# Adaptive-modulation projection moved from the Vector engine to accumulating TensorE matmuls, with its stream handshake rewired

A Trainium2 kernel in raw Bass, reviewed for correctness before it was run.

## The reference

~~~python
import math
import jax, jax.numpy as jnp
from jax import lax
import numpy as np
D_MODEL = 1024
BATCH = 1
SEQ = 512
DEPTH = 2
SSM_EXPAND = 2
SSM_D_INNER = SSM_EXPAND * D_MODEL
SSM_HEAD_DIM = 64
SSM_HEADS = SSM_D_INNER // SSM_HEAD_DIM
SSM_GROUPS = 4
SSM_STATE = 128
SSM_CONV = 4
SSM_CHUNK = 128
SSM_CONV_DIM = SSM_D_INNER + 2 * SSM_GROUPS * SSM_STATE
DIFF_HEADS = 8
DIFF_HEAD_DIM = 64
DIFF_QK_WIDTH = DIFF_HEADS * 2 * DIFF_HEAD_DIM
DIFF_V_WIDTH = DIFF_HEADS * 2 * DIFF_HEAD_DIM
ATTN_BLOCK = 128
ROPE_THETA = 10000.0
D_FF = 4 * D_MODEL
N_ADA = 6
EPS = 1e-5
IN_PROJ_WIDTHS = (SSM_D_INNER, SSM_CONV_DIM, SSM_HEADS, DIFF_QK_WIDTH, DIFF_QK_WIDTH, DIFF_V_WIDTH, D_MODEL, D_MODEL)
IN_PROJ_WIDTH = sum(IN_PROJ_WIDTHS)
kernel_name = "hybrid_ssd_diffattn_gated_block"
def split_cols(t, widths):
    idx = []
    acc = 0
    for w in widths[:-1]:
        acc += w
        idx.append(acc)
    return jnp.split(t, idx, axis=-1)
def rms_norm(x, gain):
    xf = x.astype(jnp.float32)
    y = xf * lax.rsqrt(jnp.mean(xf * xf, axis=-1, keepdims=True) + EPS)
    return (y * gain.astype(jnp.float32)).astype(x.dtype)
def lambda_init_fn(layer_idx):
    return 0.8 - 0.6 * math.exp(-0.3 * layer_idx)
def rope_tables(seq, dim):
    inv = 1.0 / (ROPE_THETA ** (jnp.arange(0, dim, 2, dtype=jnp.float32) / dim))
    ang = jnp.arange(seq, dtype=jnp.float32)[:, None] * inv[None, :]
    return jnp.cos(ang), jnp.sin(ang)
def apply_rope(t, cos, sin):
    half = t.shape[-1] // 2
    cos = cos[None, :, None, None, :]
    sin = sin[None, :, None, None, :]
    tf = t.astype(jnp.float32)
    t1, t2 = tf[..., :half], tf[..., half:]
    return jnp.concatenate([t1 * cos - t2 * sin, t2 * cos + t1 * sin], axis=-1).astype(t.dtype)
def causal_dwconv(x, w, b):
    k = w.shape[0]
    y = lax.conv_general_dilated(
        x, w[:, None, :].astype(x.dtype), window_strides=(1,), padding=[(k - 1, 0)],
        dimension_numbers=("NWC", "WIO", "NWC"), feature_group_count=x.shape[-1])
    return y + b.astype(x.dtype)
def ssd_chunked(xh, dt, a, bm, cm):
    bsz, s, h, p = xh.shape
    g, n = bm.shape[-2], bm.shape[-1]
    r = h // g
    nc, l = s // SSM_CHUNK, SSM_CHUNK
    X = (xh * dt[..., None]).reshape(bsz, nc, l, g, r, p)
    a_step = (dt * a).reshape(bsz, nc, l, g, r)
    Bc = bm.reshape(bsz, nc, l, g, n)
    Cc = cm.reshape(bsz, nc, l, g, n)
    a_cum = jnp.cumsum(a_step, axis=2)
    causal = jnp.tril(jnp.ones((l, l), dtype=bool))[None, None, :, :, None, None]
    seg = a_cum[:, :, :, None] - a_cum[:, :, None, :]
    decay = jnp.exp(jnp.where(causal, seg, -jnp.inf))
    cb = jnp.einsum("bclgn,bcsgn->bclsg", Cc, Bc)
    y_diag = jnp.einsum("bclsgr,bcsgrp->bclgrp", cb[..., None] * decay, X)
    decay_to_end = jnp.exp(a_cum[:, :, -1:] - a_cum)
    states = jnp.einsum("bclgn,bclgrp->bcgrpn", Bc, X * decay_to_end[..., None])
    chunk_decay = jnp.exp(a_cum[:, :, -1])
    def step(hstate, inp):
        s_c, d_c = inp
        return hstate * d_c[..., None, None] + s_c, hstate
    h0 = jnp.zeros((bsz, g, r, p, n), dtype=X.dtype)
    _, prev = lax.scan(step, h0, (jnp.moveaxis(states, 1, 0), jnp.moveaxis(chunk_decay, 1, 0)))
    prev = jnp.moveaxis(prev, 0, 1)
    y_off = jnp.einsum("bclgn,bcgrpn->bclgrp", Cc, prev) * jnp.exp(a_cum)[..., None]
    return (y_diag + y_off).reshape(bsz, s, h, p)
def mamba2_branch(z, xbc, dt_raw, conv_w, conv_b, dt_bias, a_log, d_skip, norm_g):
    bsz, s, _ = z.shape
    xbc = jax.nn.silu(causal_dwconv(xbc, conv_w, conv_b))
    xs, bm, cm = split_cols(xbc, (SSM_D_INNER, SSM_GROUPS * SSM_STATE, SSM_GROUPS * SSM_STATE))
    xh = xs.reshape(bsz, s, SSM_HEADS, SSM_HEAD_DIM).astype(jnp.float32)
    bm = bm.reshape(bsz, s, SSM_GROUPS, SSM_STATE).astype(jnp.float32)
    cm = cm.reshape(bsz, s, SSM_GROUPS, SSM_STATE).astype(jnp.float32)
    dt = jax.nn.softplus(dt_raw.astype(jnp.float32) + dt_bias.astype(jnp.float32))
    a = -jnp.exp(a_log.astype(jnp.float32))
    y = ssd_chunked(xh, dt, a, bm, cm) + d_skip.astype(jnp.float32)[:, None] * xh
    y = y.reshape(bsz, s, SSM_D_INNER) * jax.nn.silu(z.astype(jnp.float32))
    yg = y.reshape(bsz, s, SSM_GROUPS, SSM_D_INNER // SSM_GROUPS)
    yg = yg * lax.rsqrt(jnp.mean(yg * yg, axis=-1, keepdims=True) + EPS)
    y = yg.reshape(bsz, s, SSM_D_INNER) * norm_g.astype(jnp.float32)
    return y.astype(z.dtype)
def diff_attention_branch(q, k, v, cos, sin, lam_q1, lam_k1, lam_q2, lam_k2, subln_g, lambda_init):
    bsz, s, _ = q.shape
    h, d = DIFF_HEADS, DIFF_HEAD_DIM
    nb = s // ATTN_BLOCK
    q = apply_rope(q.reshape(bsz, s, h, 2, d), cos, sin)
    k = apply_rope(k.reshape(bsz, s, h, 2, d), cos, sin)
    v = v.reshape(bsz, s, h, 2 * d)
    lam = (jnp.exp(jnp.sum(lam_q1.astype(jnp.float32) * lam_k1.astype(jnp.float32)))
           - jnp.exp(jnp.sum(lam_q2.astype(jnp.float32) * lam_k2.astype(jnp.float32)))
           + lambda_init)
    qb = q.reshape(bsz, nb, ATTN_BLOCK, h, 2, d).transpose(1, 0, 3, 4, 2, 5)
    kt = k.transpose(0, 2, 3, 1, 4)
    vt = v.transpose(0, 2, 1, 3)
    key_pos = jnp.arange(s)
    scale = d ** -0.5
    def block(args):
        q_blk, start = args
        sc = jnp.einsum("bhiqd,bhikd->bhiqk", q_blk, kt).astype(jnp.float32) * scale
        q_pos = start + jnp.arange(ATTN_BLOCK)
        mask = key_pos[None, :] <= q_pos[:, None]
        pr = jax.nn.softmax(jnp.where(mask, sc, -jnp.inf), axis=-1)
        attn = pr[:, :, 0] - lam * pr[:, :, 1]
        return jnp.einsum("bhqk,bhkv->bhqv", attn.astype(vt.dtype), vt)
    starts = jnp.arange(nb) * ATTN_BLOCK
    o = lax.map(block, (qb, starts))
    o = o.transpose(1, 0, 3, 2, 4).reshape(bsz, s, h, 2 * d)
    o = rms_norm(o, subln_g) * (1.0 - lambda_init)
    return o.reshape(bsz, s, h * 2 * d)
def setup_inputs(seed: int = 0) -> dict:
    key = jax.random.key(seed)
    ks = jax.random.split(key, 32)
    f32 = jnp.float32
    L = DEPTH
    def nrm(k, shape, scale):
        return jax.random.normal(k, shape, f32) * scale
    u_dt = jax.random.uniform(ks[10], (L, SSM_HEADS), f32)
    dt0 = jnp.exp(u_dt * (math.log(0.1) - math.log(0.001)) + math.log(0.001))
    dt_bias = dt0 + jnp.log(-jnp.expm1(-dt0))
    a0 = jax.random.uniform(ks[11], (L, SSM_HEADS), f32, 1.0, 16.0)
    return {
        "x": nrm(ks[0], (BATCH, SEQ, D_MODEL), 1.0),
        "c": nrm(ks[1], (BATCH, D_MODEL), 1.0),
        "w_ada": nrm(ks[2], (L, D_MODEL, N_ADA * D_MODEL), 0.5 * D_MODEL ** -0.5),
        "b_ada": nrm(ks[3], (L, N_ADA * D_MODEL), 0.02),
        "norm1_g": 1.0 + nrm(ks[4], (L, D_MODEL), 0.05),
        "w_in": nrm(ks[5], (L, D_MODEL, IN_PROJ_WIDTH), D_MODEL ** -0.5),
        "conv_w": nrm(ks[6], (L, SSM_CONV, SSM_CONV_DIM), SSM_CONV ** -0.5),
        "conv_b": nrm(ks[7], (L, SSM_CONV_DIM), 0.02),
        "dt_bias": dt_bias,
        "a_log": jnp.log(a0),
        "d_skip": 1.0 + nrm(ks[12], (L, SSM_HEADS), 0.1),
        "ssm_norm_g": 1.0 + nrm(ks[13], (L, SSM_D_INNER), 0.05),
        "lam_q1": nrm(ks[14], (L, DIFF_HEAD_DIM), 0.1),
        "lam_k1": nrm(ks[15], (L, DIFF_HEAD_DIM), 0.1),
        "lam_q2": nrm(ks[16], (L, DIFF_HEAD_DIM), 0.1),
        "lam_k2": nrm(ks[17], (L, DIFF_HEAD_DIM), 0.1),
        "subln_g": 1.0 + nrm(ks[18], (L, 2 * DIFF_HEAD_DIM), 0.05),
        "w_ssm_out": nrm(ks[19], (L, SSM_D_INNER, D_MODEL), SSM_D_INNER ** -0.5),
        "w_attn_out": nrm(ks[20], (L, DIFF_V_WIDTH, D_MODEL), DIFF_V_WIDTH ** -0.5),
        "w_out": nrm(ks[21], (L, D_MODEL, D_MODEL), D_MODEL ** -0.5),
        "norm2_g": 1.0 + nrm(ks[22], (L, D_MODEL), 0.05),
        "w_ff1": nrm(ks[23], (L, D_MODEL, D_FF), D_MODEL ** -0.5),
        "w_ff2": nrm(ks[24], (L, D_FF, D_MODEL), D_FF ** -0.5),
        "final_g": 1.0 + nrm(ks[25], (D_MODEL,), 0.05),
    }
def reference(x, c, w_ada, b_ada, norm1_g, w_in, conv_w, conv_b, dt_bias, a_log, d_skip,
              ssm_norm_g, lam_q1, lam_k1, lam_q2, lam_k2, subln_g, w_ssm_out, w_attn_out,
              w_out, norm2_g, w_ff1, w_ff2, final_g):
    s = x.shape[1]
    cos, sin = rope_tables(s, DIFF_HEAD_DIM)
    c_act = jax.nn.silu(c)
    for l in range(DEPTH):
        ada = c_act @ w_ada[l] + b_ada[l]
        sh1, sc1, g1, sh2, sc2, g2 = jnp.split(ada, N_ADA, axis=-1)
        h = rms_norm(x, norm1_g[l]) * (1.0 + sc1[:, None]) + sh1[:, None]
        proj = h @ w_in[l]
        z, xbc, dt_raw, q, k, v, gate_s, gate_a = split_cols(proj, IN_PROJ_WIDTHS)
        y_ssm = mamba2_branch(z, xbc, dt_raw, conv_w[l], conv_b[l], dt_bias[l], a_log[l],
                              d_skip[l], ssm_norm_g[l]) @ w_ssm_out[l]
        y_att = diff_attention_branch(q, k, v, cos, sin, lam_q1[l], lam_k1[l], lam_q2[l],
                                      lam_k2[l], subln_g[l], lambda_init_fn(l)) @ w_attn_out[l]
        mixed = jax.nn.sigmoid(gate_s) * y_ssm + jax.nn.sigmoid(gate_a) * y_att
        x = x + g1[:, None] * (mixed @ w_out[l])
        h = rms_norm(x, norm2_g[l]) * (1.0 + sc2[:, None]) + sh2[:, None]
        u = jnp.square(jax.nn.relu(h @ w_ff1[l]))
        x = x + g2[:, None] * (u @ w_ff2[l])
    return rms_norm(x, final_g)
_drawn_inputs = setup_inputs
def setup_inputs(seed=0):
    import zlib
    import numpy as np
    out = dict(_drawn_inputs(seed))
    spreads = {}
    factors = {'norm1_g': 2.825,
     'conv_b': 8.0,
     'd_skip': 22.428,
     'ssm_norm_g': 4.93,
     'lam_q1': 3.178,
     'lam_k1': 3.831,
     'lam_q2': 3.069,
     'lam_k2': 4.256,
     'subln_g': 6.879}
    for name, (base, spread) in spreads.items():
        noise = np.random.default_rng([zlib.crc32(name.encode()), seed]).standard_normal(out[name].shape)
        drawn = base * np.exp(spread * noise) if base else spread * noise
        out[name] = __import__('jax').numpy.asarray(drawn.astype(out[name].dtype))
    for name, factor in factors.items():
        out[name] = (out[name] * factor).astype(out[name].dtype)
    return out
~~~

## The kernel before

This version passed the check below.

Parts that the change does not touch are left out, as marked.

~~~python
from contextlib import ExitStack
import numpy as np
import concourse.bass as bass
from concourse import mybir
F32 = mybir.dt.float32
F32R = mybir.dt.float32r
ALU = mybir.AluOpType
ACT = mybir.ActivationFunctionType
AX_X = mybir.AxisListType.X
P = 128
DEPTH, D, S = 2, 1024, 512
KB = D // P
TB = S // P
DI = 2 * D
GROUPS, STATE, HD = 4, 128, 64
HEADS = DI // HD
HG = HEADS // GROUPS
GW = DI // GROUPS
AH, AD = 8, 64
FF = 4 * D
CONV = 4
CONV_BLOCKS = (DI + 2 * GROUPS * STATE) // P
EPS = 1e-5
UW = 256
N_BC, N_XS, N_GATE, N_ZS, N_QKV, N_AO, N_WO, N_FF = 4, 8, 8, 16, 12, 4, 4, 32
U_BC = 0
U_XS = U_BC + N_BC
U_GATE = U_XS + N_XS
U_ZS = U_GATE + N_GATE
U_QKV = U_ZS + N_ZS
U_AO = U_QKV + N_QKV
U_WO = U_AO + N_AO
U_FF = U_WO + N_WO
UNITS = U_FF + N_FF
ADA = 6 * D // UW
PIECES = ADA + UNITS
ADA_H, PIECES_H, UNITS_H = ADA // 2, PIECES // 2, UNITS // 2
C_N1, C_CW, C_CB = 0, 8, 8 + CONV * CONV_BLOCKS
C_DSK = C_CB + CONV_BLOCKS
C_SNG = C_DSK + HEADS
C_SUB = C_SNG + DI // P
C_LAM = C_SUB + 1
C_BADA = C_LAM + 4 * AD
C_N2 = C_BADA + 6 * KB
C_DTB = C_N2 + KB
C_ALOG = C_DTB + 1
C_LI = C_ALOG + 1
C_OML = C_LI + 1
NPAR = C_OML + 1
K_C, K_FG, K_ID = 0, KB, 2 * KB
K_TRI, K_NEG = K_ID + P, K_ID + 2 * P
K_SEL = K_NEG + P
NCON = K_SEL + HEADS
NORM = {"sq": 8, "sq_used": 8, "ss": 1, "ms": 1, "rs": 1, "pre": 8, "h_hi": 8, "h_lo": 8, "bank0": 1, "bank1": 1}
PHASES = [
# ... lines 56 to 69 left out
PAIRS = AH // 2
ATT = [(pair, h, j) for pair in range(PAIRS) for h in range(2) for j in range(TB)]
TOTAL, BASE = {}, {}
# ... lines 73 to 76 left out
PER = {phase: signals for phase, _, signals in PHASES}
class Step:
# ... lines 79 to 90 left out
    def end(self):
        for name, k in self.seen.items():
            assert k == PER[self.phase][name], (self.phase, name, k)
def wait(eng, sem, value):
    eng.wait_ge(sem, value)
def build(nc, stream, dtw, params, consts, ropes, xT, xsave, out):
    ctx = ExitStack()
    with ctx:
        at = [nc.sbuf_base + (-nc.sbuf_base) % 32]
        fence = ctx.enter_context(nc.sbuf_tensor("fence", [P, 212000 // 4], F32))
# ... lines 101 to 111 left out
        w_hi = place("w_hi", [P, 2, KB, UW], F32R, r_hi)
        w_lo = place("w_lo", [P, 2, KB, UW], F32R, r_lo)
        h_hi = place("h_hi", [P, KB, S], F32R, region(K16))
        h_lo = place("h_lo", [P, KB, S], F32R, region(K16))
# ... lines 116 to 123 left out
        x = place("x", [P, KB, S], F32, r_a + K16)
        r_g = region(2 * K16)
        gates = place("gates", [P, 2 * KB, S], F32, r_g)
        gate_s, gate_a = gates[:, 0:KB], gates[:, KB:2 * KB]
        sq = place("sq", [P, 2, S], F32, r_op)
        ss = place("ss", [P, S], F32, r_op + 2 * T2)
        pre = place("pre", [P, 2, S], F32, r_op + 3 * T2)
        conv = place("conv", [P, 4, S], F32, r_op)
        ctanh = place("ctanh", [P, 4, S], F32, r_op + 4 * T2)
        xsf = place("xsf", [P, 4, S], F32, r_op + 8 * T2)
        bg = place("bg", [P, S], F32, r_op)
        cg = place("cg", [P, S], F32, r_op + T2)
        b_tok = place("b_tok", [P, TB, STATE], F32, r_op + 2 * T2)
        cbm = place("cbm", [P, TB, P], F32, r_op + 3 * T2)
        decayed = place("decayed", [P, 2, TB, P], F32, r_op + 4 * T2)
        xdt = place("xdt", [P, TB, GW], F32, r_op + 6 * T2)
        xd = place("xd", [P, TB - 1, GW], F32, r_op + 10 * T2)
        state = place("state", [P, 2, GW], F32, r_op + 13 * T2)
        y_off = place("y_off", [P, GW], F32, r_op + 15 * T2)
        ada_acc = place("ada_acc", [P, 2, UW], F32, r_g)
        dtw_raw = place("dtw_raw", [P, KB, P], F32, r_g + T2)
        dtw_hi = place("dtw_hi", [P, KB, P], F32R, r_g + 3 * T2)
        dtw_lo = place("dtw_lo", [P, KB, P], F32R, r_g + 5 * T2)
        dt_x = place("dt_x", [HEADS, S], F32, r_g + 7 * T2)
        dt_e = place("dt_e", [HEADS, S], F32, r_g + 8 * T2)
        dt_s = place("dt_s", [HEADS, S], F32, r_g + 9 * T2)
        dt_s2 = place("dt_s2", [HEADS, S], F32, r_g + 10 * T2)
        dt_p = place("dt_p", [HEADS, S], F32, r_g + 11 * T2)
        dt_one = place("dt_one", [HEADS, S], F32, r_g + 12 * T2)
        dt_cum = place("dt_cum", [HEADS, S], F32, r_g + 13 * T2)
        dt_rows = place("dt_rows", [3 * HEADS, S], F32, r_g + 14 * T2)
        qT = place("qT", [P, 2, 2, S], F32, r_a)
        kT = place("kT", [P, 2, 2, S], F32, r_a + 4 * T2)
        v_tok = place("v_tok", [P, 2, TB, UW], F32, r_a + 8 * T2)
        swap = place("swap", [P, 2, S], F32, r_a + 12 * T2)
        qc = place("qc", [P, S], F32, r_a + 14 * T2)
        probs = place("probs", [P, 2, 2, S], F32, r_g)
        probsT = place("probsT", [P, 2, S], F32, r_g + 4 * T2)
        o_n = place("o_n", [P, TB, P], F32, r_g + 6 * T2)
        relu = place("relu", [P, 4, S], F32, r_g)
        usq = place("usq", [P, 2, S], F32, r_g + 4 * T2)
        y_out = place("y_out", [P, KB, S], F32, r_g + K16)
        r_z = region(3 * T2)
        zt = place("zt", [P, 2, UW], F32, r_z)
        zh = place("zh", [P, 2, UW], F32, r_z + T2)
        yn = place("yn", [P, TB, P], F32, r_z + 2 * T2)
        seg = place("seg", [P, 2, TB, P], F32, r_z)
# ... lines 171 to 177 left out
        first = small("first", 2 + 3 * KB)
        ones, cact, g1h = first[:, 0:2], first[:, 2:2 + 2 * KB], first[:, 2 + 2 * KB:2 + 3 * KB]
        ada = small("ada", 6 * KB)
        ada_v = ada[:, :].rearrange("p (a k) -> p a k", a=6)
# ... lines 182 to 193 left out
        ms, rs, y_ms, y_rs, half,\
            mxs, mxn, den, rden = (smalls[:, 4 * n:4 * n + 4] for n in range(9))
        assert at[0] <= nc.sbuf_usable_end, (at[0], nc.sbuf_usable_end)
        def ps(name):
            return ctx.enter_context(nc.psum_tensor(name, [P, S], F32))
        gb = [ps(f"gemm{b}") for b in range(4)]
        ab = [ps(f"aux{b}") for b in range(4)]
        def sem(name):
            return ctx.enter_context(nc.semaphore(name))
        raw_in = [sem("raw_in0"), sem("raw_in1")]
        hi_ready, lo_ready = sem("hi_ready"), sem("lo_ready")
        gemm_done = sem("gemm_done")
        bank_free = [sem("bank_free0"), sem("bank_free1")]
        aux_full = [sem(f"aux_full{b}") for b in range(4)]
        aux_free = [sem(f"aux_free{b}") for b in range(4)]
        ada_step, ada_out = sem("ada_step"), sem("ada_out")
        con_in, par_in, dtw_in, x_in = sem("con_in"), sem("par_in"), sem("dtw_in"), sem("x_in")
        x_saved, x_back, rope_in, out_done = sem("x_saved"), sem("x_back"), sem("rope_in"), sem("out_done")
        ready = sem("ready")
        c_tanh, cact_ready = sem("c_tanh"), sem("cact_ready")
        S_ = {name: sem("s_" + name) for name in TOTAL if not name.startswith("bank")}
        LO_CREDIT, DONE_CREDIT, BANK_CREDIT, AUX_CREDIT, LAYER_CREDIT = 1, 4, 2, 1, 1
        SILU_CREDIT, U_CREDIT, ROPE_CREDIT, Z_CREDIT, M_CREDIT = 4, 4, 2, 1, HG
        def done_at(l, n, j):
            return l * (2 * UNITS) + n * 2 + (j + 1 + DONE_CREDIT)
        def raw_at(l, nh):
            return (l * PIECES_H + nh + 1) * 16
        def sp_program(sp):
            sp.dma_start(con[:], consts).then_inc(con_in, 16)
            sp.dma_start(x[:], xT).then_inc(x_in, 16)
            with sp.Fori(0, DEPTH) as l:
                wait(sp, S_["layer"], l + LAYER_CREDIT)
                sp.dma_start(par[:], params[bass.ds(l, 1)].rearrange("l p n -> p (l n)")).then_inc(par_in, 16)
                sp.dma_start(dtw_raw[:], dtw[bass.ds(l, 1)].rearrange("l p (k n) -> p (l k) n", k=KB)).then_inc(dtw_in, 16)
                wait(sp, x_in, 16)
                sp.dma_start(xsave, x[:]).then_inc(x_saved, 16)
                def load(piece, slot):
                    sp.dma_start(raw[:, slot], stream[bass.ds(l * PIECES + piece, 1)].rearrange(
                        "u p (k n) -> p (u k) n", k=KB)).then_inc(raw_in[slot], 16)
                for slot in range(2):
                    wait(sp, lo_ready, l * UNITS + LO_CREDIT)
                    load(slot, slot)
                with sp.Fori(1, ADA_H) as i:
                    for slot in range(2):
                        wait(sp, ada_step, l * (ADA * KB) + (i * 2 + (slot - 1)) * KB)
                        load(i * 2 + slot, slot)
                for slot in range(2):
                    wait(sp, ada_step, l * (ADA * KB) + (ADA - 1 + slot) * KB)
                    load(ADA + slot, slot)
                def units(i):
                    for slot in range(2):
                        wait(sp, lo_ready, l * UNITS + i * 2 + (slot - 1 + LO_CREDIT))
                        load(i * 2 + (ADA + slot), slot)
                with sp.Fori(1, U_QKV // 2 + 1) as i:
                    units(i)
                wait(sp, S_["z_used"], PHASES_AT(l, "z", "z_used", 2 * 9 + Z_CREDIT))
                sp.dma_start(rope_cos[:], ropes[0]).then_inc(rope_in, 16)
                sp.dma_start(rope_sin[:], ropes[1]).then_inc(rope_in, 16)
                with sp.Fori(U_QKV // 2 + 1, U_AO // 2 + 2) as i:
                    units(i)
                wait(sp, S_["o_lo"], PHASES_AT(l, "att", "o_lo", AH))
                sp.dma_start(x[:], xsave).then_inc(x_back, 16)
                with sp.Fori(U_AO // 2 + 2, UNITS_H) as i:
                    units(i)
            wait(sp, S_["pre"], DEPTH * TOTAL["pre"] + KB)
            sp.dma_start(out, y_out[:]).then_inc(out_done, 16)
            sp.wait_ge(out_done, 16)
        def PHASES_AT(l, phase, name, k):
            return l * TOTAL[name] + (BASE[phase, name] + k)
        def pe_program(pe):
            mm = nc.tensor.matmul
            pe.sem_inc(gemm_done, DONE_CREDIT)
            pe.wait_ge(con_in, 16)
            pe.wait_ge(ready, 1)
            def aux(step, b, off=0):
                pe.wait_ge(aux_free[b], step(f"bank{b}") + AUX_CREDIT)
                return ab[b]
            def open_unit(l, nh, slot):
                pe.wait_ge(lo_ready, l * UNITS + nh * 2 + (slot + 1 + LO_CREDIT))
                pe.wait_ge(bank_free[slot], (l * UNITS_H + nh) * 2 + BANK_CREDIT)
            def unit_rows(slot, k, hi, lo):
                for j in range(2):
# ... lines 276 to 280 left out
                    if k == KB - 1:
                        last.then_inc(gemm_done, 1)
            def unit(l, nh, slot, hi, lo, ready_k=None):
                open_unit(l, nh, slot)
                for k in range(KB):
# ... lines 286 to 288 left out
            def unit_tok_half(slot, t, half_k):
                o = gb[2 * slot + t // 2][:, (t % 2) * UW:(t % 2 + 1) * UW]
                toks = slice(t * P, (t + 1) * P)
                for k in range(half_k * KB // 2, (half_k + 1) * KB // 2):
                    mm(o, h_hi[:, k, toks], w_hi[:, slot, k, :], start=k == 0, stop=False)
                    mm(o, h_lo[:, k, toks], w_hi[:, slot, k, :], start=False, stop=False)
                    last = mm(o, h_hi[:, k, toks], w_lo[:, slot, k, :], start=False, stop=k == KB - 1)
                if t % 2 and half_k:
                    last.then_inc(gemm_done, 1)
            def unit_tok(l, nh, slot):
                open_unit(l, nh, slot)
# ... lines 300 to 302 left out
            def transposes(bank, source, rows=P, cols=P, n=TB):
                for t in range(n):
                    last = nc.tensor.transpose(bank[0:cols, t * P:t * P + rows], source(t), ident[0:rows, 0:rows])
                return last
            def norm(step):
                pe.wait_ge(S_["ss"], step("ss") + 1)
                b = aux(step, 0)
                for t in range(TB):
                    last = mm(b[:, t:t + 1], ss[:, t * P:(t + 1) * P], ones[:, 0:1], start=True, stop=True)
                last.then_inc(aux_full[0], 1)
                pe.wait_ge(S_["rs"], step("rs") + 1)
                b = aux(step, 1)
                for t in range(TB):
                    last = mm(b[:, t * P:(t + 1) * P], rs[:, t:t + 1].broadcast_to([P, P]), ident, start=True, stop=True)
                last.then_inc(aux_full[1], 1)
            with pe.Fori(0, DEPTH) as l:
                st = Step(l, "start")
                n = st("bank0")
                with pe.Fori(0, ADA_H) as i:
                    pe.wait_ge(aux_free[0], n + AUX_CREDIT)
                    for s in range(2):
                        pe.wait_ge(ada_step, l * (ADA * KB) + i * (2 * KB) + (s + 1) * KB)
                        for j in range(2):
                            last = mm(ab[0][:, bass.ds(i * 4 + (2 * s + j), 1)], ada_acc[:, s, j * P:(j + 1) * P],
                                      ones[:, 0:1], start=True, stop=True)
                        last.then_inc(ada_out, 1)
                pe.drain().then_inc(aux_full[0], 1)
                norm(st)
                b = aux(st, 2)
                pe.wait_ge(S_["dtw"], st.at("dtw", 1) + 1)
                for k in range(KB):
                    pe.wait_ge(S_["h_lo"], st.at("h_lo", k) + 1)
                    mm(b[:], dtw_hi[:, k, :], h_hi[:, k, :], start=k == 0, stop=False)
                    mm(b[:], dtw_hi[:, k, :], h_lo[:, k, :], start=False, stop=False)
                    last = mm(b[:], dtw_lo[:, k, :], h_hi[:, k, :], start=False, stop=k == KB - 1)
                last.then_inc(aux_full[2], 1)
                def dt_to_tokens():
                    b = aux(st, 3)
                    pe.wait_ge(S_["dt_v"], st("dt_v") + 1)
                    for t in range(TB):
                        last = nc.tensor.transpose(b[:, t * P:t * P + 3 * HEADS], dt_rows[:, t * P:(t + 1) * P],
                                                   ident[0:3 * HEADS, 0:3 * HEADS])
                    last.then_inc(aux_full[3], 1)
                    st.end()
                with pe.Fori(0, N_BC // 2) as i:
                    for slot in range(2):
                        unit(l, i + U_BC // 2, slot, h_hi, h_lo)
                def turn_xs(i, s):
                    step = Step(l, "xs", i)
                    for j in range(2):
                        pe.wait_ge(S_["silu"], step.at("silu", 2 * s + j) + (1 + SILU_CREDIT))
                        pe.wait_ge(aux_free[j], step.at(f"bank{j}", s) + AUX_CREDIT)
                        transposes(ab[j], lambda t: xsf[:, 2 * s + j, t * P:(t + 1) * P]).then_inc(aux_full[j], 1)
                def xs_round(i, first):
                    unit(l, i + U_XS // 2, 0, h_hi, h_lo)
# ... lines 358 to 366 left out
                with pe.Fori(0, GROUPS) as g:
# ... lines 368 to 372 left out
                    def diagonal(r, b):
# ... lines 374 to 376 left out
                        for t in range(TB):
                            last = mm(b[:, t * P + (r % 2) * HD:t * P + (r % 2 + 1) * HD], decayed[:, r % 2, t, :],
                                      xdt[:, t, r * HD:(r + 1) * HD], start=True, stop=True)
                        last.then_inc(S_["m_used"], 1)
                        st("m_used")
                    def chunk_state(t):
                        b = aux(st, 0)
                        if t == 0:
                            pe.wait_ge(S_["xd"], st("xd") + 1)
                            pe.wait_ge(S_["b_tok"], st("b_tok") + 1)
                        mm(b[:], b_tok[:, t, :], xd[:, t, :], start=True, stop=True).then_inc(aux_full[0], 1)
                    def off_diagonal(t):
                        b = aux(st, 0)
                        pe.wait_ge(S_["state"], st("state") + 1)
                        mm(b[:], cg[:, t * P:(t + 1) * P], state[:, (t - 1) % 2, :], start=True, stop=True)\
                            .then_inc(aux_full[0], 1)
                    def gate_parts(first, last):
                        for part in range(first, last):
                            slot, k = divmod(part, KB)
# ... lines 396 to 401 left out
                    for r in range(HG):
                        last = mm(b[:, r * TB:(r + 1) * TB], selg[:, r:r + 1].broadcast_to([2 * HEADS, P]),
                                  acum[:, P - 1:S:P], start=True, stop=True)
                    last.then_inc(aux_full[0], 1)
                    b = aux(st, 0)
                    for t in range(TB):
                        last = mm(b[:, t * P:(t + 1) * P], bg[:, t * P:(t + 1) * P], cg[:, t * P:(t + 1) * P],
                                  start=True, stop=True)
                    last.then_inc(aux_full[0], 1)
                    b = aux(st, 1)
                    transposes(b, lambda t: bg[:, t * P:(t + 1) * P]).then_inc(aux_full[1], 1)
# ... lines 413 to 472 left out
                def scores(pair, h, j):
                    if h == 0 and j == 0:
                        pe.wait_ge(S_["rope"], st.at("rope", 4 * pair + 3) + (1 + ROPE_CREDIT))
                    for part in range(2):
                        rows = slice(part * AD, (part + 1) * AD)
                        b = aux(st, part)
                        mm(b[:, 0:(j + 1) * P], qT[rows, pair % 2, h, j * P:(j + 1) * P],
                           kT[rows, pair % 2, h, 0:(j + 1) * P], start=True, stop=True).then_inc(aux_full[part], 1)
                def weigh(pair, h, j):
                    if j == 0:
# ... lines 483 to 489 left out
                    if j == TB - 1:
                        last.then_inc(aux_full[3], 1)
                def turn_probs(j):
                    b = aux(st, 2)
# ... lines 494 to 543 left out
        def act_program(act):
            A = nc.scalar.activation
            def convert(l, nh, slot):
                wait(act, raw_in[slot], raw_at(l, nh + ADA_H))
                wait(act, gemm_done, (l * UNITS + nh * 2) * 2 + (2 * slot + 2))
                A(w_hi[:, slot], raw[:, slot], ACT.Copy).then_inc(hi_ready, 1)
            def full(step, b):
                wait(act, aux_full[b], step(f"bank{b}") + 1)
# ... lines 552 to 563 left out
            act.wait_ge(con_in, 16)
            A(cact[:, KB:2 * KB], con[:, K_C:K_C + KB], ACT.Tanh, scale=0.5).then_inc(c_tanh, 1)
            act.wait_ge(x_in, 16)
            with act.Fori(0, DEPTH) as l:
# ... lines 568 to 593 left out
                def conv_seed(step, nh, slot, j, block):
# ... lines 595 to 597 left out
                    A(conv[:, c], gb[c][:], ACT.Identity, scale=cw[:, bass.ds(block * CONV + (CONV - 1), 1)],
                      bias=cw[:, bass.ds(block + CONV * CONV_BLOCKS, 1)]).then_inc(S_["seed"], 1)
                    step("seed")
                def conv_tanh(step, c):
# ... lines 602 to 613 left out
                def x_to_tok(i, s):
                    step = Step(l, "xs", i)
                    for j in range(2):
                        wait(act, aux_full[j], step.at(f"bank{j}", s) + 1)
                        A(y_tok[:, :, bass.ds(i * (4 * P) + (2 * s + j) * P, P)],
                          ab[j][:].rearrange("p (t n) -> p t n", t=TB), ACT.Copy).then_inc(aux_free[j], 1)
                def xs_round(i, first):
                    step = Step(l, "xs", i)
# ... lines 622 to 643 left out
                with act.Fori(0, GROUPS) as g:
# ... lines 645 to 647 left out
                    A(cg[:], bct[:, bass.ds(g + GROUPS, 1), :].rearrange("p a n -> p (a n)"), ACT.Copy)
                    A(selg[:], con[0:2 * HEADS, bass.ds(g * HG + K_SEL, HG)], ACT.Copy).then_inc(S_["bc_copy"], 1)
                    st("bc_copy")
                    b = full(st, 0)
# ... lines 652 to 675 left out
                with act.Fori(0, 2) as i:
# ... lines 677 to 694 left out
                    def y_high(gg, q):
                        b = full(st, q % 2)
                        A(op_hi[:, 4 * gg + q, :], b[:], ACT.Copy,
                          scale=par[:, bass.ds(i * 8 + (C_SNG + 4 * gg + q), 1)]).then_inc(S_["y_hi"], 1)
                    tanh_z(0)
                    tanh_z(1)
# ... lines 701 to 713 left out
                def take_qk(pair, u):
                    n = 3 * pair + u
                    convert(l, U_QKV // 2 + n // 2 + 1, n % 2)
                    for j in range(2):
                        wait(act, gemm_done, done_at(l, U_QKV + n, j))
                        wait(act, S_["rope"], st("rope") + 1)
                        for quarter in range(4):
                            src = quarter ^ 1
                            last = A(swap[quarter * 32:quarter * 32 + 32, j],
                                     gb[2 * (n % 2) + j][src * 32:src * 32 + 32, :], ACT.Copy)
                        last.then_inc(S_["swap"], 1)
                def take_v(pair):
                    n = 3 * pair + 2
# ... lines 727 to 781 left out
                def ff_round(i, last_round):
                    sf = Step(l, "ff", i)
                    for u in range(8):
                        if u < 6 or not last_round:
                            convert(l, i * 4 + (U_FF // 2 + u // 2 + 1), u % 2)
                        if u < 4:
                            for j in range(2):
# ... lines 789 to 793 left out
                                A(op_hi[:, 2 * u + j, :], relu[:, c], ACT.Square).then_inc(S_["u_hi"], 1)
                with act.Fori(0, 3) as i:
                    ff_round(i, False)
                ff_round(3, True)
            wait(act, S_["layer"], DEPTH + LAYER_CREDIT)
            norm(Step(DEPTH, "start"), x, None)
        def dve_program(dve):
            v = nc.vector
            TT, TS, STT = v.tensor_tensor, v.tensor_scalar, v.scalar_tensor_tensor
            def full(step, b):
                wait(dve, aux_full[b], step(f"bank{b}") + 1)
                return ab[b]
            def settle():
                dve.drain()
            v.memset(ones[:], 1.0)
            v.memset(half[:], -0.5)
            settle()
            dve.drain().then_inc(ready, 1)
            dve.sem_inc(S_["layer"], LAYER_CREDIT)
            for b in range(4):
                dve.sem_inc(aux_free[b], AUX_CREDIT)
            for s in range(2):
                dve.sem_inc(bank_free[s], BANK_CREDIT)
            dve.sem_inc(S_["m_used"], M_CREDIT)
            dve.sem_inc(S_["silu"], SILU_CREDIT)
            dve.sem_inc(S_["z_used"], Z_CREDIT)
            dve.sem_inc(S_["u_lo"], U_CREDIT)
            dve.sem_inc(S_["rope"], ROPE_CREDIT)
            dve.wait_ge(c_tanh, 1)
            TS(cact[:, 0:KB], con[:, K_C:K_C + KB], 0.5, None, ALU.mult)
            settle()
            STT(cact[:, 0:KB], cact[:, KB:2 * KB], 1.0, cact[:, 0:KB], ALU.add, ALU.mult)
            settle()
            def norm(step, mul, shift):
                for k in range(KB):
                    wait(dve, S_["sq"], step("sq") + 1)
                    if k == 0:
                        v.tensor_copy(ss[:], sq[:, 0]).then_inc(S_["sq_used"], 1)
                    else:
                        TT(ss[:], ss[:], sq[:, k % 2], ALU.add).then_inc(S_["sq_used"], 1)
                    settle()
                    step("sq_used")
                dve.drain().then_inc(S_["ss"], 1)
                b = full(step, 0)
                TS(ms[:], b[:, 0:TB], 1.0 / D, EPS, ALU.mult, ALU.add).then_inc(aux_free[0], 1)
                dve.drain().then_inc(S_["ms"], 1)
                b = full(step, 1)
                for k in range(KB + 1):
                    if k < KB:
                        if shift is not None and k >= 2:
                            wait(dve, S_["h_hi"], step.at("h_hi", k - 2) + 1)
                        dst = pre[:, k % 2] if shift is not None else y_out[:, k]
                        STT(dst, x[:, k], mul(k), b[:], ALU.mult, ALU.mult).then_inc(S_["pre"], 1)
                        if k == KB - 1:
                            dve.drain().then_inc(aux_free[1], 1)
                    if k and shift is not None:
                        wait(dve, S_["h_hi"], step("h_hi") + 1)
                        STT(h_lo[:, k - 1], pre[:, (k - 1) % 2], shift(k - 1), h_hi[:, k - 1].bitcast(F32), ALU.add,
                            ALU.subtract).then_inc(S_["h_lo"], 1)
                        settle()
            with dve.Fori(0, DEPTH) as l:
                st = Step(l, "start")
                wait(dve, par_in, (l + 1) * 16)
                lv = par[:, C_LAM:C_LAM + 4 * AD].rearrange("p (a b n) -> p a b n", a=2, b=2)
                TT(lamw[:].rearrange("p (a n) -> p a n", a=2), lv[:, :, 0, :], lv[:, :, 1, :], ALU.mult)
                settle()
                v.tensor_reduce(lams[:, 0:2], lamw[:].rearrange("p (a n) -> p a n", a=2), AX_X, ALU.add)\
                    .then_inc(S_["lam"], 1)
                TS(cw[:], par[:, C_CW:C_CW + (CONV + 1) * CONV_BLOCKS], 0.5, None, ALU.mult)
                TT(subg[:], par[:, C_SUB:C_SUB + 1], par[:, C_OML:C_OML + 1], ALU.mult)
                wait(dve, S_["lam"], st.at("lam", 1) + 1)
                TT(lams[:, 1:2], lams[:, 3:4], lams[:, 2:3], ALU.subtract)
                TS(a_neg[0:HEADS, 1:2], a_neg[0:HEADS, 0:1], -1.0, None, ALU.mult)
                settle()
                TT(lams[:, 0:1], lams[:, 1:2], par[:, C_LI:C_LI + 1], ALU.subtract)
                wait(dve, S_["dtw"], st.at("dtw", 0) + 1)
                TT(dtw_lo[:], dtw_raw[:], dtw_hi[:].bitcast(F32), ALU.subtract).then_inc(S_["dtw"], 1)
                with dve.Fori(0, ADA_H) as i:
                    for s in range(2):
                        wait(dve, raw_in[s], raw_at(l, i))
                        for k in range(KB):
                            if k == 0:
                                wait(dve, ada_out, l * ADA + i * 2 + (s + 1))
                                TS(ada_acc[:, s], raw[:, s, 0], cact[:, 0:1], None, ALU.mult).then_inc(ada_step, 1)
                            else:
                                wait(dve, ada_step, l * (ADA * KB) + i * (2 * KB) + (s * KB + k))
                                STT(ada_acc[:, s], raw[:, s, k], cact[:, k:k + 1], ada_acc[:, s], ALU.mult, ALU.add)\
                                    .then_inc(ada_step, 1)
                b = full(st, 0)
                TT(ada[:], b[:, 0:6 * KB], par[:, C_BADA:C_BADA + 6 * KB], ALU.add).then_inc(aux_free[0], 1)
                settle()
                for m, (scale_at, norm_at) in enumerate(((1, C_N1), (4, C_N2))):
                    STT(amul[:, m * KB:(m + 1) * KB], ada_v[:, scale_at, :], 1.0, par[:, norm_at:norm_at + KB],
                        ALU.add, ALU.mult)
                TS(g1h[:], ada_v[:, 2, :], 0.5, None, ALU.mult)
                settle()
                norm(st, lambda k: amul[:, k:k + 1], lambda k: ada_v[:, 0, k:k + 1])
                v.memset(dt_one[:], 1.0)
                wait(dve, S_["dt_a"], st.at("dt_a", 0) + 1)
                TS(dt_s[:], dt_e[:], 2.0, None, ALU.add)
                settle()
                v.reciprocal(dt_s2[:], dt_s[:])
                settle()
# ... lines 897 to 899 left out
                settle()
                TS(dt_p[:], dt_s2[:], 1.0 / 17, None, ALU.mult)
                for odd in (15, 13, 11, 9, 7, 5, 3):
                    settle()
                    STT(dt_p[:], dt_p[:], 1.0 / odd, dt_s2[:], ALU.add, ALU.mult)
                settle()
                STT(dt_p[:], dt_p[:], 1.0, dt_s[:], ALU.add, ALU.mult)
                TS(dt_x[:], dt_x[:], 0.0, None, ALU.max)
                settle()
                STT(dt_rows[0:HEADS], dt_p[:], 2.0, dt_x[:], ALU.mult, ALU.add)
                settle()
                TS(dt_s[:], dt_rows[0:HEADS], a_neg[0:HEADS, 1:2], None, ALU.mult)
# ... lines 912 to 925 left out
                def taps(step, nh, slot, j, block):
                    c = 2 * slot + j
                    wait(dve, S_["seed"], step("seed") + 1)
                    for lag in range(1, CONV):
                        last = STT(conv[:, c, lag:S], gb[c][:, 0:S - lag],
                                   cw[:, bass.ds(block * CONV + (CONV - 1 - lag), 1)], conv[:, c, lag:S], ALU.mult, ALU.add)
                        if lag == CONV - 1:
                            last.then_inc(bank_free[slot], 1)
                        else:
                            settle()
                    dve.drain().then_inc(S_["taps"], 1)
                def silu(step, c, dst):
                    wait(dve, S_["tanh"], step("tanh") + 1)
                    STT(dst, ctanh[:, c], 1.0, conv[:, c], ALU.add, ALU.mult).then_inc(S_["silu"], 1)
                def conv_round(step, base, block, dst):
                    for c in range(4):
# ... lines 942 to 1022 left out
                with dve.Fori(0, 2) as i:
# ... lines 1024 to 1032 left out
                    for gg in range(2):
# ... lines 1034 to 1039 left out
                        wait(dve, S_["y_sq"], st("y_sq") + 1)
                        TS(y_ms[:], y_ms[:], 1.0 / GW, EPS, ALU.mult, ALU.add).then_inc(S_["y_ms"], 1)
                        wait(dve, S_["y_rs"], st("y_rs") + 1)
                        for q in range(4):
# ... lines 1044 to 1096 left out
                def o_norm():
                    wait(dve, S_["o_sq"], st("o_sq") + 1)
                    TS(y_ms[:], y_ms[:], 1.0 / P, EPS, ALU.mult, ALU.add).then_inc(S_["o_ms"], 1)
                    wait(dve, S_["o_rs"], st("o_rs") + 1)
                    TT(o_n[:], ab[3][:].rearrange("p (t n) -> p t n", t=TB),
# ... lines 1102 to 1145 left out
                with dve.Fori(0, 4) as i:
# ... lines 1147 to 1157 left out
                    for u in range(4):
                        for j in range(2):
                            wait(dve, gemm_done, done_at(l, i * 8 + (U_FF + 4 + u), j))
                            STT(x[:, 2 * u + j], gb[2 * (u % 2) + j][:], ada_v[:, 5, 2 * u + j:2 * u + j + 1],
                                x[:, 2 * u + j], ALU.mult, ALU.add).then_inc(bank_free[u % 2], 1)
                    settle()
                dve.drain().then_inc(S_["layer"], 1)
            norm(Step(DEPTH, "start"), lambda k: con[:, K_FG + k:K_FG + k + 1], None)
        def pool_program(pool):
            gp = nc.gpsimd
            def rsqrt(src, dst, step, want, give):
                wait(pool, S_[want], step(want) + 1)
                gp.tensor_tensor(dst[:], src[:], half[:], ALU.pow).then_inc(S_[give], 1)
            def low(l, nh, slot):
                wait(pool, hi_ready, l * UNITS + nh * 2 + (slot + 1))
                gp.tensor_tensor(w_lo[:, slot], raw[:, slot], w_hi[:, slot].bitcast(F32), ALU.subtract)\
                    .then_inc(lo_ready, 1)
            pool.sem_inc(lo_ready, LO_CREDIT)
            pool.sem_inc(ada_out, 2)
            pool.wait_ge(ready, 1)
            with pool.Fori(0, DEPTH) as l:
                st = Step(l, "start")
                rsqrt(ms, rs, st, "ms", "rs")
                low(l, 0, 0)
                low(l, 0, 1)
                with pool.Fori(1, U_GATE // 2 + 1) as i:
                    low(l, i, 0)
                    low(l, i, 1)
                with pool.Fori(0, GROUPS) as g:
                    st = Step(l, "ssd", g)
                    wait(pool, S_["x_tok"], (l + 1) * TOTAL["x_tok"])
                    wait(pool, S_["dt_a"], l * TOTAL["dt_a"] + 2)
                    wait(pool, S_["m_used"], st.at("m_used", -HG) + HG + M_CREDIT)
                    def by_head(ap, c, t):
                        return ap[:, t, bass.ds(g * HG + c, HG)].unsqueeze(2).broadcast_to([P, HG, HD])
                    def heads(ap):
                        return ap.rearrange("p (h n) -> p h n", h=HG)
                    yv = y_tok[:, :, bass.ds(g * GW, GW)]
                    for t in range(TB):
                        gp.tensor_tensor(heads(xdt[:, t]), heads(yv[:, t, :]), by_head(tok, 0, t), ALU.mult)
                    pool.drain().then_inc(S_["xdt"], 1)
                    for t in range(TB - 1):
                        gp.tensor_tensor(heads(xd[:, t]), heads(xdt[:, t]), by_head(dec_tok, 0, t), ALU.mult)
                    pool.drain().then_inc(S_["xd"], 1)
                    skip = par[:, bass.ds(g * HG + C_DSK, HG)].unsqueeze(2).broadcast_to([P, HG, HD])
                    for t in range(TB):
                        gp.tensor_tensor(heads(yv[:, t, :]), heads(yv[:, t, :]), skip, ALU.mult)
                    pool.drain().then_inc(S_["dx"], 1)
                    low(l, g + (U_GATE // 2 + 1), 0)
                    low(l, g + (U_GATE // 2 + 1), 1)
# ... lines 1208 to 1243 left out
        @block.sync
        def _(sp):
            sp_program(sp)
        @block.tensor
# ... lines 1248 to 1255 left out
        @block.gpsimd
        def _(pool):
            pool_program(pool)
def _units(w):
# ... lines 1260 to 1298 left out
def _consts(a):
# ... lines 1300 to 1305 left out
    con[0:2 * HEADS, K_SEL:] = np.tile(np.eye(HEADS), (2, 1))
# ... lines 1307 to 1309 left out
    ropes = np.stack([np.tile(cos, (4, 1)), np.concatenate([-sin, sin, -sin, sin])]).astype(np.float32)
    return con, ropes
def kernel(**inputs):
# ... lines 1313 to 1326 left out
    args = [nc.dram_tensor(n, v.shape, F32, kind="ExternalInput").ap() for n, v in arrays.items()]
    args.append(nc.dram_tensor("xsave", [P, KB, S], F32, kind="Internal").ap())
    args.append(nc.dram_tensor("out", [P, KB, S], F32, kind="ExternalOutput").ap())
# ... lines 1330 to 1334 left out
~~~

## The change

The modulation vector `ada = silu(c) @ w_ada` was built by a Vector multiply-add chain into `ada_acc`, followed by a ones-matmul that summed over partitions. This version lets the PE contract each streamed piece directly against the columns of `cact`, accumulating eight K blocks per output column in PSUM. The buffer `ada_acc` and the semaphore `ada_step` go away. `ada_out` alone now returns the modulation pieces' raw slots to the loader, and `ready` also announces that `cact` is complete.

~~~diff
--- before.py
+++ after.py
@@ -139,9 +139,8 @@
         xdt = place("xdt", [P, TB, GW], F32, r_op + 6 * T2)
         xd = place("xd", [P, TB - 1, GW], F32, r_op + 10 * T2)
         state = place("state", [P, 2, GW], F32, r_op + 13 * T2)
         y_off = place("y_off", [P, GW], F32, r_op + 15 * T2)
-        ada_acc = place("ada_acc", [P, 2, UW], F32, r_g)
         dtw_raw = place("dtw_raw", [P, KB, P], F32, r_g + T2)
         dtw_hi = place("dtw_hi", [P, KB, P], F32R, r_g + 3 * T2)
         dtw_lo = place("dtw_lo", [P, KB, P], F32R, r_g + 5 * T2)
         dt_x = place("dt_x", [HEADS, S], F32, r_g + 7 * T2)
@@ -205,9 +204,9 @@
         gemm_done = sem("gemm_done")
         bank_free = [sem("bank_free0"), sem("bank_free1")]
         aux_full = [sem(f"aux_full{b}") for b in range(4)]
         aux_free = [sem(f"aux_free{b}") for b in range(4)]
-        ada_step, ada_out = sem("ada_step"), sem("ada_out")
+        ada_out = sem("ada_out")
         con_in, par_in, dtw_in, x_in = sem("con_in"), sem("par_in"), sem("dtw_in"), sem("x_in")
         x_saved, x_back, rope_in, out_done = sem("x_saved"), sem("x_back"), sem("rope_in"), sem("out_done")
         ready = sem("ready")
         c_tanh, cact_ready = sem("c_tanh"), sem("cact_ready")
@@ -234,12 +233,12 @@
                     wait(sp, lo_ready, l * UNITS + LO_CREDIT)
                     load(slot, slot)
                 with sp.Fori(1, ADA_H) as i:
                     for slot in range(2):
-                        wait(sp, ada_step, l * (ADA * KB) + (i * 2 + (slot - 1)) * KB)
+                        wait(sp, ada_out, l * ADA + i * 2 + (slot - 1))
                         load(i * 2 + slot, slot)
                 for slot in range(2):
-                    wait(sp, ada_step, l * (ADA * KB) + (ADA - 1 + slot) * KB)
+                    wait(sp, ada_out, l * ADA + (ADA - 1 + slot))
                     load(ADA + slot, slot)
                 def units(i):
                     for slot in range(2):
                         wait(sp, lo_ready, l * UNITS + i * 2 + (slot - 1 + LO_CREDIT))
@@ -320,12 +319,13 @@
                 n = st("bank0")
                 with pe.Fori(0, ADA_H) as i:
                     pe.wait_ge(aux_free[0], n + AUX_CREDIT)
                     for s in range(2):
-                        pe.wait_ge(ada_step, l * (ADA * KB) + i * (2 * KB) + (s + 1) * KB)
+                        pe.wait_ge(raw_in[s], raw_at(l, i))
                         for j in range(2):
-                            last = mm(ab[0][:, bass.ds(i * 4 + (2 * s + j), 1)], ada_acc[:, s, j * P:(j + 1) * P],
-                                      ones[:, 0:1], start=True, stop=True)
+                            for k in range(KB):
+                                last = mm(ab[0][:, bass.ds(i * 4 + (2 * s + j), 1)], raw[:, s, k, j * P:(j + 1) * P],
+                                          cact[:, k:k + 1], start=k == 0, stop=k == KB - 1)
                         last.then_inc(ada_out, 1)
                 pe.drain().then_inc(aux_full[0], 1)
                 norm(st)
                 b = aux(st, 2)
@@ -806,10 +806,8 @@
             def settle():
                 dve.drain()
             v.memset(ones[:], 1.0)
             v.memset(half[:], -0.5)
-            settle()
-            dve.drain().then_inc(ready, 1)
             dve.sem_inc(S_["layer"], LAYER_CREDIT)
             for b in range(4):
                 dve.sem_inc(aux_free[b], AUX_CREDIT)
             for s in range(2):
@@ -822,9 +820,9 @@
             dve.wait_ge(c_tanh, 1)
             TS(cact[:, 0:KB], con[:, K_C:K_C + KB], 0.5, None, ALU.mult)
             settle()
             STT(cact[:, 0:KB], cact[:, KB:2 * KB], 1.0, cact[:, 0:KB], ALU.add, ALU.mult)
-            settle()
+            dve.drain().then_inc(ready, 1)
             def norm(step, mul, shift):
                 for k in range(KB):
                     wait(dve, S_["sq"], step("sq") + 1)
                     if k == 0:
@@ -867,19 +865,8 @@
                 settle()
                 TT(lams[:, 0:1], lams[:, 1:2], par[:, C_LI:C_LI + 1], ALU.subtract)
                 wait(dve, S_["dtw"], st.at("dtw", 0) + 1)
                 TT(dtw_lo[:], dtw_raw[:], dtw_hi[:].bitcast(F32), ALU.subtract).then_inc(S_["dtw"], 1)
-                with dve.Fori(0, ADA_H) as i:
-                    for s in range(2):
-                        wait(dve, raw_in[s], raw_at(l, i))
-                        for k in range(KB):
-                            if k == 0:
-                                wait(dve, ada_out, l * ADA + i * 2 + (s + 1))
-                                TS(ada_acc[:, s], raw[:, s, 0], cact[:, 0:1], None, ALU.mult).then_inc(ada_step, 1)
-                            else:
-                                wait(dve, ada_step, l * (ADA * KB) + i * (2 * KB) + (s * KB + k))
-                                STT(ada_acc[:, s], raw[:, s, k], cact[:, k:k + 1], ada_acc[:, s], ALU.mult, ALU.add)\
-                                    .then_inc(ada_step, 1)
                 b = full(st, 0)
                 TT(ada[:], b[:, 0:6 * KB], par[:, C_BADA:C_BADA + 6 * KB], ALU.add).then_inc(aux_free[0], 1)
                 settle()
                 for m, (scale_at, norm_at) in enumerate(((1, C_N1), (4, C_N2))):
@@ -1172,9 +1159,8 @@
                 wait(pool, hi_ready, l * UNITS + nh * 2 + (slot + 1))
                 gp.tensor_tensor(w_lo[:, slot], raw[:, slot], w_hi[:, slot].bitcast(F32), ALU.subtract)\
                     .then_inc(lo_ready, 1)
             pool.sem_inc(lo_ready, LO_CREDIT)
-            pool.sem_inc(ada_out, 2)
             pool.wait_ge(ready, 1)
             with pool.Fori(0, DEPTH) as l:
                 st = Step(l, "start")
                 rsqrt(ms, rs, st, "ms", "rs")
~~~

## The check

The check is the build for the chip, then a run in the instruction-level simulator with its race detector on. The run must end, and the outputs must be finite and agree with the reference within bounds. The ways it can end:

A. it passes
B. a data race: two accesses to the same memory (SBUF, PSUM or DRAM) that nothing orders, a PSUM bank conflict among them
C. a semaphore race: a wait that different increments can meet, or an increment or clear that is not ordered with a wait and can change what the wait sees
D. deadlock or hang: instructions wait on each other for ever, whether the build finds the cycle, the simulator stops, or the run times out
E. NaN or inf turns up in an output or on the way
F. wrong values: finite, but they differ from the reference by more than the check allows
G. a read of memory that was never written or still holds another tile's data, or an access out of bounds
H. the build refuses the kernel: no space, an operand or instruction that the hardware rules do not allow, or a check of the builder such as low-precision accumulation
I. the chip stops the program with an error

## The review, before the run

**Arithmetic and layout.** The old path formed sum_k raw[p,s,k,n]·cact[p,k] and then summed over p with `ones`. The new matmul takes `raw[:, s, k, j*P:(j+1)*P]` as stationary and `cact[:, k:k+1]` as moving, so column `i*4 + (2*s+j)` gets the same double sum. Twelve trips of four columns fill columns 0 to 47, which is what DVE reads as `b[:, 0:6*KB]`. The shapes match the existing norm matmul: a 128×128 F32 stationary and a one-column F32 moving operand. `raw` is plain F32, since Pool subtracts with it without a bitcast. Only the fp32 summation order changes.

**PSUM accumulation.** All columns share bank `ab[0]`. Each `start=k == 0` clears the written-bits of the whole bank but not the data, as the Trainium skill's PSUM page states. Loop order is j outside and k inside, so a column's eight matmuls finish before the next start. No open group loses its bits, and finished columns are never accumulated again. With M=128, all quadrants are covered.

**Bank handover.** PE waits `aux_free[0] >= n + AUX_CREDIT` before writing. DVE reads only after `pe.drain().then_inc(aux_full[0], 1)`. Both are unchanged.

**Raw slots.** A DMA writes a slot, and PE reads it after `pe.wait_ge(raw_in[s], raw_at(l, i))`, which is (56l+i+1)·16. Each slot receives 56 loads per layer, so load i of the layer meets exactly that value. PE raises `ada_out` on the last of the 16 matmuls of a piece, and matmuls complete in order, so it covers every read.

**Loader counts.** Piece 2i+slot reuses the slot of piece 2i+slot−2, which is finished at count 2i+slot−1. That is the value in `l * ADA + i * 2 + (slot - 1)`. For i=1, slot 0 the wait is 1, meaning piece 0 is done. The first two unit loads wait for 23 and 24, meaning pieces 22 and 23 are done. `pool.sem_inc(ada_out, 2)` is gone, so the count starts at 0, and 24 increments per layer match `l * ADA`.

**Semaphore races.** PE is the only engine that increments `ada_out`. On each `raw_in`, the next DMA is issued only after PE passed its wait (through `ada_out`), or after ACT and Pool consumed a unit (through `hi_ready` and `lo_ready`). No two loads of one slot are in flight.

**Startup, the least trusted place.** `ready` now follows `dve.wait_ge(c_tanh, 1)`. ACT raises `c_tanh` after `act.wait_ge(con_in, 16)` alone in the shown code. SP issues the constants DMA unconditionally. The `layer` credit comes before DVE's wait, and Pool's `lo_ready` credit comes before Pool's own wait on `ready`. No cycle appears. One would exist only if the omitted ACT lines waited on `ready` before the tanh, and those lines sit among helper definitions. The drain carrying `ready` covers both memsets and the final `STT` into `cact`, so PE reads finished data. The credits now precede `ready`, which is a stronger order than before.

**Lost implied orders.** PE no longer waits on DVE's `ada_step` inside this loop. `dtw_lo`, `ss` and `rs` each have their own waits (`S_["dtw"]`, `S_["ss"]`, `S_["rs"]`). Layer 1's raw loads still sit behind `S_["layer"]` and `lo_ready`. SP's later loads of ropes and `x` wait on `z_used` and `o_lo`, which come after this layer's earlier DVE work. DVE's `ada` write is ordered through `aux_full[0]`, and `settle()` follows it. `cact` is never rewritten.

**Build.** The dynamic one-column output was already used. The remaining exposure is a leftover use of a removed name in omitted lines, or register use from 32 dynamic matmuls per trip instead of 4.

Chances: A 0.90, B 0.02, C 0.02, D 0.02, E 0.005, F 0.01, G 0.005, H 0.015, I 0.005.

Forecast: A

## The result

The version passed the check.

## Which parts matter

Each of these was run through the same check:

- the change without its part at lines 209 to 209 (from `ada_step, ada_out = sem("ada_step"), sem("ada_out")`) of the kernel before: passed the check

## Why

The change replaces three handoffs on the way from the weight stream to `ada`. Each of the new ones is closed by a line of code.

**Slot release.** `ada_out` now has one source: PE's `last.then_inc(ada_out, 1)`, once per piece, 24 per layer. With `pool.sem_inc(ada_out, 2)` removed, the count equals finished pieces. SP waits for `l * ADA + i * 2 + (slot - 1)` before reloading a slot. At l=0, i=1 that is 1 for slot 0 (piece 0 done) and 2 for slot 1 (piece 1 done). The first two unit loads wait for 23 and 24, so pieces 22 and 23 are done.

Had the Pool credit of 2 stayed, piece 2 could be loaded over piece 0 while PE still read it. That would be a race on `raw`, and possibly two loads on one `raw_in`. That variant was not run.

**Slot arrival.** Each slot takes 56 loads per layer, and PE waits `raw_at(l, i)` = (56l+i+1)·16. In layer 1 the first loads wait for `lo_ready` at 88+1. Pool's 88 subtractions of layer 0 plus its credit reach that value, so every reader of the old slots has finished.

**Accumulation in one bank.** The 48 columns share `ab[0]`, and each opening matmul clears the written-bits of the bank it touches, not the data (the Trainium skill, PSUM page). With `for j` outside and `for k in range(KB)` inside, a column receives all eight blocks before the next one opens. Finished columns keep their values.

With the loops swapped, the start for j=1 would clear the bit of j=0. On the chip, the k=1 matmul into j=0 would then overwrite its first block, leaving finite wrong values in half the columns. That was not run either.

**The moving operand.** PE now reads `cact` directly, and DVE writes it last in the startup `STT`. `dve.drain().then_inc(ready, 1)` follows that `STT`, and PE waits `ready`. At the old place, after the two memsets, `ready` would not have ordered `cact` before PE's first matmul.

Moving it adds the chain constants DMA, ACT tanh, `c_tanh`, DVE, `ready`. None of the links shown waits on `ready`. Pool gives its `lo_ready` credit, for which SP waits, before its own wait on `ready`, and SP does not wait on `ready`. The pass shows that the omitted ACT lines close no cycle.

**Result handover.** Twelve trips of four columns fill 0 to 47, the range of `b[:, 0:6*KB]`. DVE reads it only after `pe.drain().then_inc(aux_full[0], 1)`. The sum is the same double sum over p and k in another order.

**What the evidence decides.** The only run with a part left out kept the old declaration of `ada_step`, and it passed. Dropping that name is therefore cleanup: the unused semaphore broke nothing in this check. No run leaves out the `ready` move, the removed credit, the new wait values or the loop order, so their necessity rests on reading. The size of the numerical margin is not shown.

## On a chip

The pass says nothing of the time on a chip, nor of how far the chip's fp32 matmul sums differ from the simulator's; nothing shown settles either. Releasing a slot on the last of sixteen matmuls is supported by the Trainium skill's TensorE page, which states that matmuls complete in program order.

## The review in hindsight

The forecast was right. The deciding steps were counts made with numbers. Loader waits of 1, 23 and 24 were matched to finished pieces once the Pool credit was gone, and `raw_at(l, i)` was matched to 56 loads per slot and layer. The note that j is outside and k inside settled the PSUM question, where a bank shared by many short groups can go wrong.

The review put least trust in the startup chain and said what would break it: omitted ACT lines waiting on `ready` before the tanh. The pass shows that no such cycle exists. It also shows that the other stated exposures, a leftover use of a removed name and register use from 32 dynamic matmuls per trip, did not come true. No real flaw stands out.

## What to carry to other kernels

When a semaphore loses one of its roles, recount it from zero: remove credits that served the old waiter, and work the first, second and last wait of each remaining one with numbers. When an operand gains a new reading engine, check that the signal this engine waits on comes after the operand's last write. When several accumulation groups share a PSUM bank, let each group finish before the next one starts, because a start clears the bank's written-bits in the quadrants it writes.
